# A change to a kernel

A Trainium2 kernel in Tile for eight cores. Each change is traced through the code before it is run; then its result is given, and at the end why.

## The inputs

From the reference program:

~~~python
D_MODEL = 1024
BATCH = 1
SEQ = 256
DEPTH = 2
DEC_BATCH = 1
DEC_SEQ = 512
PAST_LEN = 128
N_MEM = 256
HY_WIDTH = 512
HY_CONV = 3
HY_EMB = 33
HY_BANDS = (HY_EMB - 1) // 2
HY_ORDER = 64
HY_DECAY_TARGET = 1e-2
HY_FAST_PCT = 0.3
HY_SLOW_PCT = 1.5
SSM_WIDTH = 512
SSM_HEAD_DIM = 64
SSM_HEADS = SSM_WIDTH // SSM_HEAD_DIM
SSM_GROUPS = 2
SSM_STATE = 128
SSM_CONV = 5
SSM_CHUNK = 128
BC_WIDTH = SSM_GROUPS * SSM_STATE
XBC_WIDTH = SSM_WIDTH + 2 * BC_WIDTH
MIX_WIDTH = HY_WIDTH + SSM_WIDTH
IN_WIDTH = 3 * HY_WIDTH + SSM_WIDTH + XBC_WIDTH + 2 * SSM_HEADS
XA_HEADS = 4
XA_HEAD_DIM = D_MODEL // XA_HEADS
D_FF = 4 * D_MODEL
EPS = 1e-5
kernel_name = "hyena_ssd_parallel_encoder"
f32 = jnp.float32
~~~

The reference program's inputs, by name, type and shape, before any split over the cores:

~~~text
x_prompt: bfloat16 [1, 256, 1024]
x_sample: bfloat16 [1, 512, 1024]
mem_prompt: bfloat16 [1, 256, 1024]
mem_sample: bfloat16 [1, 256, 1024]
norm_mix: bfloat16 [2, 1024]
w_in: bfloat16 [2, 1024, 3088]
hy_conv_w: bfloat16 [2, 3, 1536]
hy_conv_b: bfloat16 [2, 1536]
hy_fw1: bfloat16 [2, 33, 64]
hy_fb1: bfloat16 [2, 64]
hy_fw2: bfloat16 [2, 64, 64]
hy_fb2: bfloat16 [2, 64]
hy_fw3: bfloat16 [2, 64, 1024]
hy_fb3: bfloat16 [2, 1024]
hy_sin_freq: bfloat16 [2, 64]
hy_bias: bfloat16 [2, 512]
hy_norm: bfloat16 [2, 512]
ssm_conv_w: bfloat16 [2, 5, 1024]
ssm_conv_b: bfloat16 [2, 1024]
ssm_dt_bias: bfloat16 [2, 2, 8]
ssm_A_log: bfloat16 [2, 2, 8]
ssm_D: bfloat16 [2, 8]
ssm_norm: bfloat16 [2, 512]
w_out: bfloat16 [2, 1024, 1024]
norm_xattn: bfloat16 [2, 1024]
norm_mem: bfloat16 [2, 1024]
w_q: bfloat16 [2, 1024, 1024]
w_kv: bfloat16 [2, 1024, 2048]
w_o: bfloat16 [2, 1024, 1024]
norm_mlp: bfloat16 [2, 1024]
w_up: bfloat16 [2, 1024, 4096]
w_down: bfloat16 [2, 4096, 1024]
norm_final: bfloat16 [1024]
~~~

## The kernel

This version passes the check below. Parts that the changes do not touch are left out, as marked.

~~~python
import math
import numpy as np
import concourse.bass as bass
import concourse.tile as tile
from concourse import mybir
BF = mybir.dt.bfloat16
HF = mybir.dt.float16
FR = mybir.dt.float32r
F32 = mybir.dt.float32
ALU = mybir.AluOpType
AF = mybir.ActivationFunctionType
AX = mybir.AxisListType
# ... lines 13 to 25 left out
def _tables():
# ... lines 27 to 32 left out
    for L in (512, 256):
# ... lines 34 to 40 left out
        db = d.copy()
        db[0] = 0.0
        dec.append(np.stack([d, db], axis=1)[order])
        ks = np.concatenate([np.arange(0, L, 2), np.arange(1, L, 2)])
        ang = math.pi * (ks[:, None] + 0.5) * (np.arange(H)[None, :] + 0.5) / L
        for m in (np.cos(ang) + np.sin(ang), np.cos(ang) - np.sin(ang)):
            fwd.append(m.T.reshape(H // 128, 128, L).transpose(1, 0, 2).reshape(128, -1))
            inv.append(m.reshape(L // 128, 128, H).transpose(1, 0, 2).reshape(128, -1))
        wk = (ks + 0.5) * math.pi / L / 2
        tp.append(((np.cos(wk) + np.sin(wk)) / (4 * L)).reshape(-1, 128).T)
        tm.append(((np.cos(wk) - np.sin(wk)) / (4 * L)).reshape(-1, 128).T)
    feats = np.concatenate(feats, axis=1).astype(np.float32)
    hi = _bf16(feats)
    t["feats"] = np.concatenate([hi, _bf16(feats - hi)], axis=0)
# ... lines 55 to 58 left out
    for r in range(8):
        rows = []
        for d in dec:
            L = d.shape[0]
            rows.append(d[:, :, 64 * r:64 * r + 64].reshape(L // 128, 128, 128).transpose(1, 0, 2).reshape(128, -1))
# ... lines 64 to 82 left out
def kernel(tc, ins, outs):
# ... lines 84 to 90 left out
    pools = [tc.sbuf_pool(name="const", bufs=1), tc.sbuf_pool(name="w16", bufs=4), tc.sbuf_pool(name="wl", bufs=1),
             tc.sbuf_pool(name="work", bufs=1), tc.sbuf_pool(name="rot", bufs=2), tc.psum_pool(name="ps", bufs=8)]
    entered = [p.__enter__() for p in pools]
    ET = mybir.EngineType
    try:
        with tc.manual_schedule(engines={ET.PE, ET.Activation, ET.DVE, ET.SP}):
            _body(tc, nc, ins, outs, D, *entered)
    finally:
        for p in reversed(pools):
            p.__exit__(None, None, None)
def _body(tc, nc, ins, outs, D, cp, wp16, wl, wk, rt, pp):
    V, S, G, PE = nc.vector, nc.scalar, nc.gpsimd, nc.tensor
# ... lines 103 to 109 stand in the diff
               hT=9344, sb=15488, rv=21632, rl=27776, on=30848, scr=45696,
               wdt_t=9344, wdt_f=10368, sc_t=10624, crow=14464, feats=11520, junk=17536, junk2=18048, zf=28032, dtr=53376, rbm=6144, wdt_g=10368, ma2=26240, mb2=28288, wdt16=11008, rdg=21120)
    def ar(shape, dt, name, bufs=1):
        return wk.tile(shape, dt, name=name, tag="ar_" + name, offset=OFF[name], bufs=bufs)
    def dbg(name, ap):
        if DBG is not None:
            DBG(nc, name, ap)
    def ps(dt=F32):
        return pp.tile([128, 512 if dt == F32 else 1024], dt, name="ps", tag="ps")
# ... lines 119 to 132 left out
    def bc(ap, shape):
        return ap.to_broadcast(shape)
    fw1 = cp.tile([66, 2, 64], BF, name="fw1")
    for a in range(2):
        S.dma_start(out=fw1[33 * a:33 * a + 33], in_=ins["hy_fw1"].rearrange("l e o -> e l o"))
    fcol = cp.tile([128, 3], BF, name="fcol")
    for i, n in enumerate(("hy_fb1", "hy_fb2", "hy_sin_freq")):
        S.dma_start(out=fcol[:, i:i + 1], in_=ins[n].rearrange("l o -> (l o)").unsqueeze(1))
    tab(SILU)
    feats = ar([66, 768], BF, "feats")
    G.dma_start(out=feats[:], in_=D["feats"][:, :])
    fw2 = cp.tile([128, 128], BF, name="fw2")
    V.memset(fw2[:], 0.0)
    for l in range(2):
        G.dma_start(out=fw2[64 * l:64 * l + 64, 64 * l:64 * l + 64], in_=ins["hy_fw2"][l])
    xrow = [wp16.tile([128, 4, 1024], BF, name="w8", tag="w8") for _ in range(2)]
    memr = wp16.tile([128, 4, 1024], BF, name="w8", tag="w8")
    xsv = ins["x_sample"][0].rearrange("(j p) f -> p j f", p=128)
    xpv = ins["x_prompt"][0].rearrange("(j p) f -> p j f", p=128)
    cst = cp.tile([128, 6, 128], BF, name="cst")
    SY.dma_start(out=cst[:], in_=D["cst"].rearrange("p (a b) -> p a b", a=6))
    ident, negf, negb, halfm, meanm, ones = (cst[:, i, :] for i in range(6))
    for j in range(4):
        SY.dma_start(out=xrow[0][:, j], in_=xsv[:, j])
    prow = cp.tile([96, 128], BF, name="prow")
# ... lines 158 to 166 stand in the diff
        return i
    WCOL = ((256, 2048 + 512), (320, 1024), (128, 2048), (192, 512), (0, 1536), (64, 0))
    def load_win(l, cols=range(6), w=None):
        w = w or wl.tile([128, 8, 384], BF, name="win")
        src = ins["w_in"][l].rearrange("(k p) f -> p k f", p=128)
        for i in cols:
            col, base = WCOL[i]
            wdma(w[:, :, col:col + 64], src[:, :, bass.ds(off + base, 64)])
        return w
    def load_wkv(l):
        w = wl.tile([128, 8, 2, 128], BF, name="wkv")
        src = ins["w_kv"][l].rearrange("(k p) (a f) -> p k a f", p=128, a=2)
        for a in range(2):
            wdma(w[:, :, a, :], src[:, :, a, bass.ds(pid * 128, 128)])
        return w
    def load_sq(name, l):
        w = [wp16.tile([128, 4, 1024], BF, name="w8", tag="w8") for _ in range(2)]
        if name == "w_out":
            s0 = ins["w_out"][l, 512:1024, :].rearrange("(r p) f -> p r f", p=64)
            s1 = ins["w_out"][l, 0:512, :].rearrange("(r p) f -> p r f", p=64)
            for q in range(2):
                wdma(w[q][0:64], s0[:, 4 * q:4 * q + 4])
                wdma(w[q][64:128], s1[:, 4 * q:4 * q + 4])
        else:
            src = ins[name][l].rearrange("(k p) f -> p k f", p=128)
            for q in range(4):
                wdma(w[q // 2][:, 2 * (q % 2):2 * (q % 2) + 2], src[:, 2 * q:2 * q + 2])
        return w
    def load_mlp(l):
        wm = wl.tile([128, 8192], BF, name="WM", tag="WM")
        u = wm[:, 0:4096].rearrange("p (k f) -> p k f", k=8)
        src = ins["w_up"][l].rearrange("(k p) f -> p k f", p=128)
        for q in range(2):
            wdma(u[:, 4 * q:4 * q + 4], src[:, 4 * q:4 * q + 4])
        d = wm[:, 4096:8192].rearrange("p (k f) -> p k f", k=4)
        src = ins["w_down"][l].rearrange("(k p) f -> p k f", p=128)
        for q in range(2):
            wdma(d[:, 2 * q:2 * q + 2], src[:, 2 * q:2 * q + 2])
        return u, d
    win = load_win(0, (0, 1))
# ... lines 207 to 209 left out
    SY.dma_start(out=fw3[:], in_=ins["hy_fw3"].rearrange("l o (d c) -> (l o) d c", d=2)[:, :, bass.ds(off, 64)])
    brow = cp.tile([1, 4, 64], BF, name="brow")
    SY.dma_start(out=brow[:], in_=ins["hy_fb3"].rearrange("l (d c) -> (l d) c", d=2)[:, bass.ds(off, 64)].unsqueeze(0))
    hbrow = cp.tile([1, 2, 64], BF, name="hbrow")
    SY.dma_start(out=hbrow[:], in_=ins["hy_bias"][:, bass.ds(off, 64)].unsqueeze(0))
    wdt16 = ar([128, 2, 8, 2], BF, "wdt16")
    for l in range(2):
        for d in range(2):
            SY.dma_start(out=wdt16[:, l, :, d:d + 1], in_=ins["w_in"][l].rearrange("(k p) f -> p k f", p=128)[:, :, bass.ds(pid + (3072 + 8 * d), 1)])
    srow = cp.tile([1, 10], BF, name="srow")
    for i, n in enumerate(("ssm_dt_bias", "ssm_A_log")):
        SY.dma_start(out=srow[:, 4 * i:4 * i + 4], in_=ins[n].rearrange("l d h -> (l d) h")[:, bass.ds(pid, 1)].rearrange("a o -> o a"))
    SY.dma_start(out=srow[:, 8:10], in_=ins["ssm_D"][:, bass.ds(pid, 1)].rearrange("a o -> o a"))
    load_win(0, (2, 3), win)
    crow = ar([12, 3, 128], BF, "crow")
    V.memset(crow[:], 0.0)
    cw = ins["hy_conv_w"].rearrange("l t (g c) -> (l t) g c", g=3)
# ... lines 227 to 235 left out
    G.dma_start(out=trif[:], in_=D["trif"].rearrange("p (a b) -> p a b", a=3))
# ... lines 237 to 258 left out
    wkv = load_wkv(0)
    for i, n in enumerate(("mem_sample", "mem_prompt")):
        wdma(memr[:, 2 * i:2 * i + 2], ins[n][0].rearrange("(j p) f -> p j f", p=128))
# ... lines 262 to 267 left out
    identh = cp.tile([128, 128], HF, name="identh")
# ... lines 269 to 275 left out
    def mk_winr(eng, g):
        eng.tensor_tensor(winr[:, :, g * 128:(g + 1) * 128], win[:, :, g * 128:(g + 1) * 128], bc(nmix[0].unsqueeze(2), [128, 8, 128]), ALU.mult)
    xT = ar([128, 8, 768], FR, "xT")
    rss = cp.tile([128, 10], F32, name="rss")
    junk = ar([128, 1024], BF, "junk")
    rb = ar([128, 768], F32, "rb")
    rbm = ar([128, 512], F32, "rbm")
    def x_in(J, eng):
        src = xrow[J // 4][:, J % 4]
        p_ = ps(BF)
        for k in range(8):
            PE.transpose(p_[:, k * 128:(k + 1) * 128], src[:, k * 128:(k + 1) * 128], ident)
        eng(xT[:, :, J * 128:(J + 1) * 128], p_[:].rearrange("p (k r) -> p k r", k=8))
    def x_sq(J):
        S.activation(junk[:], xrow[J // 4][:, J % 4], AF.Square, accum_out=rss[:, J:J + 1])
    def rowbc(cols, dst):
        n = len(cols)
        p = ps()
        for i, J in enumerate(cols):
            rdg = ar([128, 128], F32, "rdg", bufs=6)
            V.tensor_scalar(rdg[:], identf[:], rss[:, J:J + 1], None, ALU.mult)
            PE.matmul(p[:, i * 128:(i + 1) * 128], onesf, rdg[:], start=True, stop=True)
        S.copy(dst, p[:, 0:n * 128])
    nxa = [prm[:, 16 + 8 * l:24 + 8 * l] for l in range(2)]
    nmem = [prm[:, 32 + 8 * l:40 + 8 * l] for l in range(2)]
    nmlp = [prm[:, 48 + 8 * l:56 + 8 * l] for l in range(2)]
    nfin = prm[:, 64:72]
    nout = [prm[:, 72 + 8 * l:80 + 8 * l] for l in range(2)]
    scl = cp.tile([128, 10], F32, name="scl")
    negA = cp.tile([128, 4], F32, name="negA")
    wdt = cp.tile([128, 2, 8, 4], HF, name="wdt")
# ... lines 307 to 309 left out
    def params_to_columns():
        p_ = ps(BF)
# ... lines 312 to 314 left out
        V.tensor_copy(cbias[0:64].rearrange("p l g -> p g l"), cprm[0:64, :, 10:12])
        V.tensor_copy(cbias[64:128].rearrange("p l g -> p g l"), cprm[64:128, :, 6:8])
    def gains_to_columns():
        p_ = ps(BF)
        PE.transpose(p_[:, 0:88], prow[0:88, :], ident[0:88, 0:88])
        V.tensor_copy(prm[:, 16:88], p_[:, 16:88])
    def scalars_to_columns():
# ... lines 322 to 329 stand in the diff
        V.tensor_copy(wdt[:, :, :, 0:2], wdtf[:])
        V.tensor_tensor(wdt[:, :, :, 2:4], wdtf[:], wdt[:, :, :, 0:2], ALU.subtract)
    def stat(sq, n, mat, out):
        p = ps()
        for k in range(8):
            PE.matmul(p[:, 0:n], mat, sq[:, k], start=(k == 0), stop=(k == 7))
        S.activation(out, p[:, 0:n], AF.Ln, bias=epsT[:, 0:1])
        S.activation(out, out, AF.Exp, scale=-0.5)
    def normed(h, gain):
        sq = rt.tile([128, 8, 48], BF, name="sqh")
        S.activation(sq[:], x[:, :, h, :], AF.Square)
        xw = rt.tile([128, 8, 48], F32, name="xwh", bufs=1)
        V.tensor_tensor(xw[:], x[:, :, h, :], bc(gain.unsqueeze(2), [128, 8, 48]), ALU.mult)
        r = rt.tile([128, 48], F32, name="rh")
        stat(sq, 48, meanm, r[:])
        u = rt.tile([128, 8, 48], HF, name="uh")
# ... lines 346 to 352 stand in the diff
    def make_diag(l, eng):
        lo, hi = slice(0, 64), slice(64, 128)
        for g in (2, 1, 0):
            n = (10, 5, 0)[g]
            if g:
                eng.tensor_tensor(dg[lo, n:n + 5, lo], bc(ident[lo, lo].unsqueeze(1), [64, 5, 64]), bc(cprm[lo, g, 5 * l:5 * l + 5].unsqueeze(2), [64, 5, 64]), ALU.mult)
                n += 1
            eng.tensor_tensor(dg[hi, n:n + 3, hi], bc(ident[hi, hi].unsqueeze(1), [64, 3, 64]), bc(cprm[hi, g, 3 * l:3 * l + 3].unsqueeze(2), [64, 3, 64]), ALU.mult)
# ... lines 361 to 373 left out
    def filter_net(get):
        V.tensor_scalar(frs[:], fcol[:, 2:3], 1.0 / (2 * math.pi), None, ALU.mult)
        V.tensor_tensor(fbs[:], fcol[:, 0:2], bc(frs[:], [128, 2]), ALU.mult)
        G.tensor_copy(fw2f[:], fw2[:])
# ... lines 378 to 380 left out
        def lin(st):
            for o0, w in ((0, 512), (512, 256)):
                p_ = ps()
                sl = slice(o0, o0 + w)
# ... lines 385 to 388 left out
                if st:
                    S.activation(y[:, sl], p_[:, 0:w], AF.Identity, bias=fbs[:, st:st + 1], scale=frs[:, 0:1])
                else:
                    V.tensor_scalar(y[:, sl], p_[:, 0:w], frs[:, 0:1], fbs[:, st:st + 1], ALU.mult, ALU.add)
                eng = V if st else G
                eng.tensor_scalar(k[:, sl], y[:, sl], MAGIC, MAGIC, ALU.add, ALU.subtract)
                eng.tensor_tensor(y[:, sl], y[:, sl], k[:, sl], ALU.subtract)
        def sin(st):
            for o0, w in ((0, 512), (512, 256)):
                sl = slice(o0, o0 + w)
                S.activation((h2 if st else h1)[:, sl], y[:, sl], AF.Sin, scale=2 * 3.1415925)
        return lin, sin
    def spectra(l, get):
        hp = l == 0
# ... lines 403 to 405 left out
        pmf = d6(get(768, F32)) if hp else None
        pmh = d6(get(768, HF))
        pml = d6(get(768, HF)) if hp else None
        ta, tb, td, te = (base[:, 256 * i:256 * i + 256].rearrange("p (f c) -> p f c", f=4) for i in range(4))
        def part_a():
            f3 = fw3f[64 * l:64 * l + 64]
            for t0, nt in ((0, 4), (4, 2)):
                p = ps()
                PE.matmul(p[:, 0:nt * 128], ones[0:1, :], bc(brow[:, 2 * l:2 * l + 2, :].rearrange("p d c -> p (d c)").unsqueeze(1), [1, nt, 128]), start=True, stop=False)
# ... lines 415 to 418 left out
        def taps(eng):
            dst = pmf if hp else pmh
            eng.tensor_tensor(pms[:, :, 0, :], hd[:, :, 0, :], hd[:, :, 1, :], ALU.add)
            eng.tensor_tensor(pms[:, :, 1, :], hd[:, :, 0, :], hd[:, :, 1, :], ALU.subtract)
            for a, b, h in ((0, 0, 2), (4, 4, 1)):
                for o, op in ((0, ALU.add), (h, ALU.subtract)):
                    eng.tensor_tensor(dst[:, a + o:a + o + h], pms[:, a:a + h], pms[:, a + h:a + 2 * h], op)
            if hp:
                S.copy(pmh, pmf)
                eng.tensor_tensor(pml, pmf, pmh, ALU.subtract)
        KR = wl.tile([128, 6, 64], F32, name="KR")
        KS = wl.tile([128, 6, 64], F32, name="KS")
        def part_b(which):
            for m, t0, nt in ((fws, 0, 4), (fwp, 4, 2))[which:which + 1]:
                hh = nt // 2
                pa, pb = ps(), ps()
                for a, pt in ((0, pa), (1, pb)):
                    for f in range(nt):
                        o = t0 + hh * ((f >= hh) ^ a)
                        terms = [(0, pmh, t) for t in range(hh)]
                        if hp:
                            terms += [(0, pml, t) for t in range(hh)] + [(1, pmh, t) for t in range(hh)]
                        for i, (c, v, t) in enumerate(terms):
# ... lines 442 to 444 left out
                tp = bc(theta[:, t0:t0 + nt].unsqueeze(2), [128, nt, 64])
                tm = bc(theta[:, 6 + t0:6 + t0 + nt].unsqueeze(2), [128, nt, 64])
# ... lines 447 to 450 left out
                V.tensor_tensor(KR[:, t0:t0 + nt], ta[:, 0:nt], tb[:, 0:nt], ALU.add)
                V.tensor_tensor(KS[:, t0:t0 + nt], td[:, 0:nt], te[:, 0:nt], ALU.subtract)
            return KR, KS
        return part_a, taps, part_b
    memT = cp.tile([128, 8, 512], BF, name="memT")
    def mem_prep():
        junk2 = ar([128, 1024], BF, "junk2")
        for J in range(4):
            S.activation(junk2[:], memr[:, J], AF.Square, accum_out=rss[:, 6 + J:7 + J])
        G.tensor_scalar(rss[:, 6:10], rss[:, 6:10], 1.0 / 1024, EPS, ALU.mult, ALU.add)
        G.tensor_tensor(rss[:, 6:10], rss[:, 6:10], mhalf[:, 0:4], ALU.pow)
        yield
        for J in range(4):
            p_ = ps(BF)
            for k in range(8):
                PE.transpose(p_[:, k * 128:(k + 1) * 128], memr[:, J, k * 128:(k + 1) * 128], ident)
            S.copy(memT[:, :, J * 128:(J + 1) * 128], p_[:].rearrange("p (k r) -> p k r", k=8))
        rowbc(range(6, 10), rbm[:])
# ... lines 469 to 496 stand in the diff
        def send():
            xchg(K, kk[:], "main", repeat=AG)
            xchg(Vt, vvt[:], "main", repeat=AG)
            return K, Vt
        yield send
    x = cp.tile([128, 8, 2, 48], F32, name="x")
    def final(h):
        u = normed(h, nfin)
        p = ps(HF)
        for k in range(8):
            PE.transpose(p[0:48, k * 128:(k + 1) * 128], u[:, k], identh[:])
        on = ar([48, 1024], BF, "on", bufs=2)
        S.copy(on[:], p[0:48, :])
# ... lines 510 to 512 left out
        S.dma_start(out=outs[0][0].rearrange("(r h c) f -> h c r f", r=8, h=2)[h], in_=oe[32:48])
# ... lines 514 to 520 left out
    def half_in(l, h, E, P, dtr):
        e = E[h]
        p = ps()
        for k in range(8):
            PE.matmul(p[0:4, 0:384], wdt[:, l, k], e[:, :, k, :], start=(k == 0), stop=(k == 7))
        pv = p[0:4, 0:384].rearrange("p (r c) -> p r c", r=8)
        V.tensor_copy(dtr[:, 0:512].rearrange("p (r h c) -> p r h c", r=8, h=2)[:, :, h, :], pv[:, :, 0:32])
        V.tensor_copy(dtr[:, 512:768].rearrange("p (r h c) -> p r h c", r=8, h=2)[:, :, h, :], pv[:, :, 32:48])
        for g in (2, 1, 0):
            p = ps()
            for k in range(8):
                PE.matmul(p[:, 0:384], win[:, k, g * 128:(g + 1) * 128], e[:, :, k, :], start=(k == 0), stop=(k == 7))
            pv = p[:, 0:384].rearrange("p (r c) -> p r c", r=8)
            V.tensor_copy(P[:, g, 2:514].rearrange("p (r h c) -> p r h c", r=8, h=2)[:, :, h, :], pv[:, :, 0:32])
            S.copy(P[:, g, 518:774].rearrange("p (r h c) -> p r h c", r=8, h=2)[:, :, h, :], pv[:, :, 32:48])
    mhalf = cp.tile([128, 8], F32, name="mhalf")
    G.memset(mhalf[:], -0.5)
    scr = scratch(0)
    keep = cp.tile([128, 12], F32, name="keep")
    G.memset(keep[:], 1.0)
    for i in (0, 4, 6, 8):
        G.memset(keep[:, i:i + 1], 0.0)
    flin, fsin = filter_net(scr)
    P = new_P()
    vc = V.tensor_copy
    def warm(n, rhs):
        p = ps()
        for i in range(n):
            PE.matmul(p[:], ident, rhs, start=(i == 0), stop=(i == n - 1))
    flin(0)
    for J in range(6):
        x_in(J, S.copy if J == 5 else vc)
# ... lines 553 to 555 left out
        if J == 1:
            p_ = ps(BF)
# ... lines 558 to 566 left out
    for l in range(2):
        hp = l == 0
        Pf = P[:].bitcast(F32)
        def proj(g):
            for c0, n, o in ((0, 512, 2), (512, 256, 518)):
                p = ps()
                for k in range(8):
                    PE.matmul(p[:, 0:n], winr[:, k, g * 128:(g + 1) * 128], xT[:, k, c0:c0 + n], start=(k == 0), stop=(k == 7))
                yield p, g, c0, n, o
        def pev(items):
            for p, g, c0, n, o in items:
                V.tensor_tensor(P[:, g, o:o + n], p[:, 0:n], rb[:, c0:c0 + n], ALU.mult)
# ... lines 579 to 588 left out
        zz = ar([128, 768], F32, "zz")
        xs = ar([64, 768], F32, "xs")
        x0 = ar([128, 768], F32, "x0")
        gs = ar([64, 768], F32, "gs")
# ... lines 593 to 689 left out
        def w_add():
            V.tensor_tensor(Wv4, Wv4, Wd[:, 0:512].rearrange("p (j f) -> p j f", j=4), ALU.add)
            V.tensor_tensor(Wv2, Wv2, Wd[:, 512:768].rearrange("p (j f) -> p j f", j=2), ALU.add)
        zf = ar([128, 768], F32, "zf")
        zrh = ar([128, 6, 64], HF, "zrh")
        zrl = ar([128, 6, 64], HF, "zrl")
# ... lines 696 to 701 left out
        def z_rows():
            p = ps()
            for J in range(6):
                PE.transpose(p[:, J * 64:(J + 1) * 64], zf[64:128, J * 128:(J + 1) * 128], identf[64:128, 64:128])
            zh = zrh[:].rearrange("p j c -> p (j c)")
            S.copy(zh, p[:, 0:384])
            if hp:
                V.tensor_tensor(zrl[:].rearrange("p j c -> p (j c)"), p[:, 0:384], zh, ALU.subtract)
# ... lines 710 to 712 left out
        def zdft(i):
            m, _, t0, nt, L, w, o_, c0 = segs[i]
            hh = nt // 2
            p = ps()
            zps.append(p)
            for a in range(2):
                for f in range(nt):
                    o = (a * nt + f) * 64
                    b = t0 + hh * ((f >= hh) ^ a)
                    terms = [(0, zrh, t) for t in range(hh)]
                    if hp:
                        terms += [(0, zrl, t) for t in range(hh)] + [(1, zrh, t) for t in range(hh)]
                    for j, (c, v, t) in enumerate(terms):
                        PE.matmul(p[:, o:o + 64], m[c][:, a, t, f * 128:(f + 1) * 128], v[:, b + t], start=(j == 0), stop=(j == len(terms) - 1))
        def spectral(i):
# ... lines 728 to 731 left out
            pv = zps[i][:, 0:2 * n].rearrange("p (a n) -> p a n", a=2)
# ... lines 733 to 758 left out
        def hy_out(i, p2):
            _, m, t0, nt, L, w, o_, c0 = segs[i]
            n2 = L // 2
            yo = ybuf[64:128].rearrange("p s (h c) -> p s h c", h=2)[:, :, :, o_:o_ + w]
            ye = ar([128, 512], F32, "yt")
            h = slice(64, 128)
            S.copy(ye[h, 0:n2], p2[h, 0:n2])
            yy = ar([128, 512], F32, "yt2")
            V.tensor_tensor(yy[h, 0:n2], ye[h, 0:n2], p2[h, n2:L], ALU.add)
            V.tensor_tensor(yy[h, L - 1:n2 - 1:-1], ye[h, 0:n2], p2[h, n2:L], ALU.subtract)
            V.tensor_tensor(yo, hv(yy[h, 0:L]), hv(x0[h, c0:c0 + L]), ALU.mult)
        def silu_xs():
            for p, n, o in c1:
                S.activation(xs[:, o:o + n], p[0:64, 0:n], AF.Silu, bias=cbias[0:64, l, 1:2])
        def silu_gate():
            S.activation(gs[:, 0:512], Pf[0:64, 0, 2:514], AF.Silu)
            S.activation(gs[:, 512:768], Pf[0:64, 0, 518:774], AF.Silu)
        xs16 = ar([128, 768], HF, "xs16")
        xsr = ar([128, 6, 64], HF, "xsr")
        def xs_rows():
            G.tensor_copy(xs16[0:64], xs[:])
            p = ps(HF)
            for J in range(6):
                PE.transpose(p[:, J * 64:(J + 1) * 64], xs16[0:64, J * 128:(J + 1) * 128], identh[0:64, 0:64])
            V.tensor_copy(xsr[:].rearrange("p j c -> p (j c)"), p[:, 0:384])
        Bt = ar([128, 768], HF, "Bt")
        Ct = ar([128, 768], HF, "Ct")
        if hp:
            gv = V.partition_id()
            pidg = gv // 4
        def bc_heads():
            for hh in range(2):
                for q in range(2):
                    cq = slice(384 * q, 384 * q + 384)
                    rq = slice(64 * q, 64 * q + 64)
                    V.tensor_copy(Bt[64 * hh:64 * hh + 64, cq], BCe[rq, bass.ds(pidg * 2 + hh, 1), :].rearrange("p o f -> p (o f)"))
                    V.tensor_copy(Ct[64 * hh:64 * hh + 64, cq], BCe[rq, bass.ds(pidg * 2 + 4 + hh, 1), :].rearrange("p o f -> p (o f)"))
        M = W
        def g_mm(J):
            n, b0, lo = (512, 0, J * 128) if J < 4 else (256, 512, 512 + (J - 4) * 128)
            p = ps()
            PE.matmul(p[:, 0:n], Bt[:, lo:lo + 128], Ct[:, b0:b0 + n], start=True, stop=True)
# ... lines 801 to 804 left out
        def ssm_mm(j0, nt, L):
            p = ps()
            for t in range(nt):
                PE.matmul(p[0:64, 0:L], xsr[:, j0 + t], M[:, wof(j0 + t):wof(j0 + t) + L], start=(t == 0), stop=(t == nt - 1))
            return p
        def ssm_out(p, L, o, w):
            c0 = 0 if o == 0 else 512
            yt = ar([128, 512], F32, "yt2")
# ... lines 813 to 880 stand in the diff
            cums = dt_sums(xb, ax)
            tab(SILU)
            conv(2, ev3)
            xchg(BCe[:], BCm[:], "main", repeat=AG)
            csb, csT = dt_cums(*cums)
            conv(1, ev2)
            silu_xs()
            z_fold()
            z_rows()
# ... lines 890 to 892 left out
            KR, KS = KRS
            zdft(0)
            zdft(1)
            w_mats(0, csb, csT)
            w_mats(1, csb, csT)
            xs_rows()
        if not hp:
            s0, s1 = spectral(0), spectral(1)
            Y0 = next(s0)
            bc_heads()
            w_add()
            pg = [g_mm(J) for J in range(3)]
            g_w(0, pg[0])
            next(s0)
            p0 = inverse(0, Y0)
            Y1 = next(s1)
            g_w(1, pg[1])
            next(s1)
            pg += [g_mm(J) for J in range(3, 6)]
        p1 = inverse(1, Y1)
# ... lines 913 to 922 stand in the diff
        dbg("ybuf%d" % l, ybuf)
# ... lines 924 to 992 stand in the diff
        Pm = ar([96, 4, 256], HF, "Pm")
        mx = wk.tile([96, 4], F32, name="mx")
# ... lines 995 to 1004 stand in the diff
                    t = (2 * hq + hh) * 2 + kk
                    PE.matmul(o, qTs[:, t], K[:, t, 0:256], start=(kk == 0), stop=False)
                    PE.matmul(o, qTp[:, t], K[:, t, 256:512], start=False, stop=(kk == 1))
            hs = slice(2 * hq, 2 * hq + 2)
            V.tensor_reduce(mx[:, hs], p[0:96].rearrange("p (a b) -> p a b", a=2), AX.X, ALU.max, negate=True)
            for hh in range(2):
                h4 = 2 * hq + hh
                S.activation(Pm[:, h4], p[0:96, hh * 256:(hh + 1) * 256], AF.Exp, bias=mx[:, h4:h4 + 1], accum_out=sm[:, h4:h4 + 1])
        for hq in range(2):
            hs = slice(2 * hq, 2 * hq + 2)
            V.reciprocal(rs[:, hs], sm[:, hs])
            pT = ps(HF)
            for hh in range(2):
                h4 = 2 * hq + hh
                V.tensor_scalar(Pm[:, h4], Pm[:, h4], rs[:, h4:h4 + 1], None, ALU.mult)
                for kk in range(2):
                    i = hh * 2 + kk
                    PE.transpose(pT[:, i * 96:(i + 1) * 96], Pm[:, h4, kk * 128:(kk + 1) * 128], identh[0:96, 0:96])
            V.tensor_copy(PT[:, 4 * hq:4 * hq + 4].rearrange("p a b -> p (a b)"), pT[:, 0:384])
        oT = ar([128, 8, 96], HF, "oT")
        for q in range(2):
            p = ps()
            for c in range(4):
                ct = 4 * q + c
                h4 = ct // 2
                for kk in range(2):
                    PE.matmul(p[:, c * 96:c * 96 + 64], Vt[:, ct, kk * 128:(kk + 1) * 128], PT[:, 2 * h4 + kk, 0:64], start=(kk == 0), stop=(kk == 1))
                for kk in range(2):
                    PE.matmul(p[:, c * 96 + 64:c * 96 + 96], Vt[:, ct, 256 + kk * 128:256 + (kk + 1) * 128], PT[:, 2 * h4 + kk, 64:96], start=(kk == 0), stop=(kk == 1))
            ov = oT[:, 4 * q:4 * q + 4].rearrange("p m (h c) -> p m h c", h=2)
# ... lines 1035 to 1052 stand in the diff
                p = ps()
                for k in range(8):
# ... lines 1055 to 1061 stand in the diff
            for m in range(4):
                p = ps()
                for f in range(4):
                    PE.matmul(p[:, 0:384], wdn[:, f, (4 * q + m) * 128:(4 * q + m + 1) * 128], hT[:, f], start=(f == 0), stop=(f == 3))
                if m % 2:
                    S.copy(sb[:, :, m, :], p[:, 0:384].rearrange("p (s c) -> p s c", s=8))
                else:
                    V.tensor_copy(sb[:, :, m, :], p[:, 0:384].rearrange("p (s c) -> p s c", s=8))
            rv = ar([128, 8, 192], HF, "rv", bufs=2)
            xchg(rv[:], sb[:].rearrange("p s m c -> p s (m c)"), "main", rearrange=A2A)
            return rv
        def reduce(rv, h, q):
            p = ps()
            for r in range(8):
                PE.matmul(p[:, 0:192], identh[:], rv[:, r], start=(r == 0), stop=(r == 7))
# ... lines 1077 to 1082 stand in the diff
        reduce(rv00, 0, 0)
        reduce(rv01, 0, 1)
        rv10 = down(hT1, 0)
        E0 = after(0)
        rv11 = down(hT1, 1)
        if l == 0:
            make_diag(1, V)
# ... lines 1090 to 1098 left out
        E1 = after(1)
        dbg("xmlp%d" % l, x)
        if l == 0:
            E.append(E1)
            kv = kv_send()
            KRS = sp1[2](0)
            sp1[2](1)
            wup, wdn = load_mlp(1)
            wo = load_sq("w_o", 1)
~~~

## The check

Each version is built for the chip and then run in the instruction-level simulator with its race detector on. The run must end, and the outputs must be finite and agree with the reference within bounds. A version can fail by a data race, a semaphore race, a deadlock, NaN or inf, wrong values, a read of memory that it has not written, or a refusal by the build. The simulator fills memory that was never written with NaN and refuses most reads of bytes that still belong to an earlier tile. Tile gives a tile its slot at its first write; tiles of one tag take their slots in the order in which the code first writes them, while other ready work may be reordered; a deadlock over slots is found when the kernel is built.

## Change 1, to the kernel above

~~~diff
--- before.py
+++ after.py
@@ -103,7 +103,7 @@
     SY = nc.sync
     pid = SY.partition_id()
     OFF = dict(P=0, W=9344, Wd=14976, BCe=21120, BCm=27264, vv=28032, xT=31104, E=33408,
-               zz=16512, xs=34176, x0=37248, gs=40320, Bt=43392, Ct=44928, zrh=46464, zrl=47232, xsr=48000, xs16=48768,
+               zz=16512, xs=34176, x0=37248, gs=40320, Bt=43392, Ct=44928, zrh=16512, zrl=17280, xsr=48000, xs16=48768,
                ma=50304, mb=52352, Y=52352, yt=54400, yt2=22144, Y2=24192, rb=55680, kvk=56448, kvv=58496, wkvh=0, wkvl=4096,
                ybuf=14976, yr=18048, ysq=9344, yw=10880, ynh=13952, ynl=15488, xsq=21120, xwf=22656, xwh=25728, xwl=27264,
                qTs=31104, qTp=34176, Pm=37248, PT=39296, oT=40832,
@@ -158,9 +158,11 @@
     SY.dma_start(out=prow[0:16], in_=ins["norm_mix"].rearrange("l (k p) -> (l k) p", p=128))
     pid = SY.partition_id()
     off = pid * 64
-    wdma_hist = []
-    def wdma(out, in_, depth=3):
+    wdma_hist, hold, up_last = [], [], []
+    def wdma(out, in_, depth=2):
         i = SY.dma_start(out=out, in_=in_)
+        if hold:
+            tc.add_manual_dep(i.ins, hold.pop(), mybir.DependencyInfo(mybir.DependencyClass.Sync, mybir.DependencyReason.DATA), reason="after the gather")
         if len(wdma_hist) >= depth:
             tc.add_manual_dep(i.ins, wdma_hist[-depth], mybir.DependencyInfo(mybir.DependencyClass.Sync, mybir.DependencyReason.DATA), reason="throttle")
         wdma_hist.append(i.ins.name)
@@ -322,8 +324,6 @@
         p_ = ps()
         PE.matmul(p_[:, 0:10], ones[0:1, :], srow[:], start=True, stop=True)
         V.tensor_copy(scl[:], p_[:, 0:10])
-        S.activation(negA[:], scl[:, 4:8], AF.Exp)
-        V.tensor_scalar(negA[:], negA[:], -1.0, None, ALU.mult)
         wdtf = ar([128, 2, 8, 2], F32, "wdt_f")
         V.tensor_tensor(wdtf[:, 0], wdt16[:, 0], bc(nmix[0].unsqueeze(2), [128, 8, 2]), ALU.mult)
         V.tensor_copy(wdtf[:, 1], wdt16[:, 1])
@@ -346,7 +346,8 @@
         V.tensor_tensor(u[:], xw[:], bc(r[:].unsqueeze(1), [128, 8, 48]), ALU.mult)
         return u
     def norm_gather(h, gain):
-        u = normed(h, gain)
+        return gather(normed(h, gain))
+    def gather(u):
         e = ar([128, 8, 8, 48], HF, "E", bufs=2)
         xchg(e[:].rearrange("p r k c -> p r (k c)"), u[:].rearrange("p k c -> p (k c)"), "main", repeat=AG)
         return e
@@ -469,28 +470,36 @@
         yield
     def kv_part(l, wkv):
         hp = l == 0
-        wh = ar([128, 8, 256], HF, "wkvh")
         wf = wkv[:].rearrange("p k a f -> p k (a f)")
-        (G if hp else V).tensor_tensor(wh[:], wf, bc(nmem[l].unsqueeze(2), [128, 8, 256]), ALU.mult)
         if hp:
-            wlo = ar([128, 8, 128], HF, "wkvl")
-            for k in range(8):
-                V.scalar_tensor_tensor(wlo[:, k], wkv[:, k, 0, :], nmem[l][:, k:k + 1], wh[:, k, 0:128], ALU.mult, ALU.subtract)
+            t = wp16.tile([128, 4, 1024], BF, name="w8", tag="w8")
+            t = t[:].rearrange("p a b -> p (a b)").bitcast(HF)
+            wh = t[:, 0:2048].rearrange("p (k f) -> p k f", k=8)
+            wlo = t[:, 2048:3072].rearrange("p (k f) -> p k f", k=8)
+            G.tensor_tensor(wh, wf, bc(nmem[l].unsqueeze(2), [128, 8, 256]), ALU.mult)
+            tf = t[:, 3072:4096].bitcast(F32).rearrange("p (k f) -> p k f", k=4)
+            for k in range(0, 8, 4):
+                G.tensor_tensor(tf, wkv[:, k:k + 4, 0, :], bc(nmem[l][:, k:k + 4].unsqueeze(2), [128, 4, 128]), ALU.mult)
+                G.tensor_tensor(wlo[:, k:k + 4], tf, wh[:, k:k + 4, 0:128], ALU.subtract)
+        else:
+            wh = ar([128, 8, 256], HF, "wkvh")
+            V.tensor_tensor(wh[:], wf, bc(nmem[l].unsqueeze(2), [128, 8, 256]), ALU.mult)
         yield
         kdt = FR if hp else HF
         kk = ar([128, 512], kdt, "kvk")
-        p = ps()
+        pk = ps()
         ws = [wh[:, k, 0:128] for k in range(8)] + ([wlo[:, k] for k in range(8)] if hp else [])
         for i, w in enumerate(ws):
-            PE.matmul(p[:], w, memT[:, i % 8], start=(i == 0), stop=(i == len(ws) - 1))
-        V.tensor_tensor(kk[:], p[:], rbm[:], ALU.mult)
+            PE.matmul(pk[:], w, memT[:, i % 8], start=(i == 0), stop=(i == len(ws) - 1))
         vvt = ar([128, 512], HF, "kvv")
-        p = ps()
+        pv = ps()
         for mt in range(4):
             for k in range(8):
-                PE.matmul(p[:, mt * 128:(mt + 1) * 128], memT[:, k, mt * 128:(mt + 1) * 128], wh[:, k, 128:256], start=(k == 0), stop=(k == 7))
+                PE.matmul(pv[:, mt * 128:(mt + 1) * 128], memT[:, k, mt * 128:(mt + 1) * 128], wh[:, k, 128:256], start=(k == 0), stop=(k == 7))
+        yield
+        V.tensor_tensor(kk[:], pk[:], rbm[:], ALU.mult)
         for mt in range(4):
-            S.activation(vvt[:, mt * 128:(mt + 1) * 128], p[:, mt * 128:(mt + 1) * 128], AF.Copy, scale=rss[:, 6 + mt:7 + mt])
+            S.activation(vvt[:, mt * 128:(mt + 1) * 128], pv[:, mt * 128:(mt + 1) * 128], AF.Copy, scale=rss[:, 6 + mt:7 + mt])
         kvt = wl.tile([128, 12288], BF, name="KV", tag="KV")
         K = kvt[:, 0:8192 if hp else 4096].bitcast(kdt).rearrange("p (r f) -> p r f", r=8)
         Vt = kvt[:, 8192:12288].bitcast(HF).rearrange("p (r f) -> p r f", r=8)
@@ -813,68 +822,76 @@
             V.scalar_tensor_tensor(yt[0:64, 0:L], xs[:, c0:c0 + L], scl[0:64, 8 + l:9 + l], p[0:64, 0:L], ALU.mult, ALU.add)
             V.tensor_tensor(ybuf[0:64].rearrange("p s (h c) -> p s h c", h=2)[:, :, :, o:o + w], hv(yt[0:64, 0:L]), hv(gs[:, c0:c0 + L]), ALU.mult)
         if hp:
-            i2 = list(proj(2))
+            g2 = proj(2)
+            i2 = [next(g2)]
             rowbc(range(0, 4), rb[:, 0:512])
             rowbc(range(4, 6), rb[:, 512:768])
+            i2 += list(g2)
+            flin(1)
             params_to_columns()
             make_diag(0, G)
             mk_winr(G, 0)
+            pev(i2)
+            fsin(1)
             scalars_to_columns()
-            pev(i2)
-            flin(1)
-            fsin(1)
             i1 = list(proj(1))
             tab(LNEXP)
+            S.activation(negA[:], scl[:, 4:8], AF.Exp)
             xb, ax = dt_rows()
+            V.tensor_scalar(negA[:], negA[:], -1.0, None, ALU.mult)
             pev(i1)
             cums = dt_sums(xb, ax)
             tab(SILU)
             conv(2, ev3)
             xchg(BCe[:], BCm[:], "main", repeat=AG)
+            wout = load_sq("w_out", 0)
+            win = load_win(1)
             V.tensor_copy(fw3f[:], fw3[:].rearrange("p d c -> p (d c)"))
             spec_a, spec_taps, spec_b = spectra(0, scr)
             spec_a()
+            spec_taps(V)
             csb, csT = dt_cums(*cums)
+            mg = mem_prep()
+            next(mg)
             conv(1, ev2)
             z_fold()
+            KR, KS = spec_b(0)
+            z_rows()
+            zdft(0)
             i0 = list(proj(0))
-            spec_taps(V)
             silu_xs()
             pev(i0)
-            z_rows()
             silu_gate()
+            spec_b(1)
+            zdft(1)
             conv(0, ev1)
             tab(LNEXP)
-            mg = mem_prep()
-            next(mg)
-            zdft(0)
-            KR, KS = spec_b(0)
+            gains_to_columns()
+            kvg = kv_part(0, wkv)
+            next(kvg)
+            wkv = load_wkv(1)
+            wup, wdn = load_mlp(0)
             w_mats(0, csb, csT)
             bc_heads()
-            xs_rows()
             s0, s1 = spectral(0), spectral(1)
             Y0 = next(s0)
-            spec_b(1)
-            zdft(1)
             w_mats(1, csb, csT)
-            gains_to_columns()
+            xs_rows()
             p_ = ps(BF)
             for k in range(8):
                 PE.transpose(p_[:, k * 96:(k + 1) * 96], xr[0:96, k * 128:(k + 1) * 128], ident[0:96, 0:96])
+            Y1 = next(s1)
             next(s0)
-            Y1 = next(s1)
+            w_add()
             S.copy(x[:].rearrange("p k h r -> p k (h r)"), p_[:, 0:768].rearrange("p (k r) -> p k r", k=8))
-            w_add()
             pg = [g_mm(J) for J in range(3)]
             next(s1)
             p0 = inverse(0, Y0)
-            next(mg)
             g_w(0, pg[0])
             g_w(1, pg[1])
             pg += [g_mm(J) for J in range(3, 6)]
-            kvg = kv_part(0, wkv)
-            next(kvg)
-            kv0 = lambda: next(kvg)
+            next(mg)
+            wq = load_sq("w_q", 0)
         else:
             half_in(1, 1, E, P, dtr)
             xb, ax = dt_rows()
@@ -913,10 +930,10 @@
         g_w(2, pg[2])
         g_w(3, pg[3])
         pe0 = ssm_mm(0, 4, 512)
-        hy_out(0, p0)
         g_w(4, pg[4])
         g_w(5, pg[5])
         pe1 = ssm_mm(4, 2, 256)
+        hy_out(0, p0)
         hy_out(1, p1)
         ssm_out(pe0, 512, 0, 32)
         ssm_out(pe1, 256, 32, 16)
@@ -924,69 +941,62 @@
         yr = ar([128, 8, 96], F32, "yr")
         xchg(yr[:], ybuf[:], "main", rearrange=A2A)
         if l == 0:
-            wout = load_sq("w_out", 0)
-            wq = load_sq("w_q", 0)
-            kv = kv0()()
+            next(kvg)
             wo = load_sq("w_o", 0)
-            wup, wdn = load_mlp(0)
         ysq = ar([128, 8, 96], BF, "ysq")
         S.activation(ysq[:], yr[:], AF.Square)
         yw = ar([128, 8, 96], F32, "yw")
         V.tensor_tensor(yw[:], yr[:], bc(nout[l].unsqueeze(2), [128, 8, 96]), ALU.mult)
         ry = wk.tile([128, 96], F32, name="ry")
         stat(ysq, 96, halfm, ry[:])
-        def hilo(name, src, mul=None):
-            hi = ar([128, 8, 96], HF, name + "h")
-            if not hp:
-                V.tensor_tensor(hi[:], src, mul, ALU.mult)
-                return [hi]
-            lo = ar([128, 8, 96], HF, name + "l")
-            for q in range(2):
-                s = slice(4 * q, 4 * q + 4)
-                V.tensor_tensor(src[:, s], src[:, s], mul[:, s], ALU.mult)
-                S.copy(hi[:, s], src[:, s])
-                V.tensor_tensor(lo[:, s], src[:, s], hi[:, s], ALU.subtract)
-            return [hi, lo]
-        def dense(wt, acts):
+        if l == 0:
+            kv = next(kvg)()
+        xf = x[:].rearrange("p k h c -> p k (h c)")
+        ryb = bc(ry[:].unsqueeze(1), [128, 4, 96])
+        ynh = ar([128, 8, 96], HF, "ynh")
+        ynl = ar([128, 8, 96], HF, "ynl")
+        for q in range(2):
+            s = slice(4 * q, 4 * q + 4)
+            V.tensor_tensor(ynh[:, s], yw[:, s], ryb, ALU.mult)
+            if hp:
+                V.tensor_tensor(yw[:, s], yw[:, s], ryb, ALU.mult)
+                V.tensor_tensor(ynl[:, s], yw[:, s], ynh[:, s], ALU.subtract)
+        def dense(wt, acts, hook=None):
             for q in range(2):
                 p = ps()
                 for m in range(4):
-                    for i, act in enumerate(acts):
-                        for k in range(8):
-                            PE.matmul(p[:, m * 96:(m + 1) * 96], wt[k // 4][:, k % 4, (4 * q + m) * 128:(4 * q + m + 1) * 128], act[:, k], start=(k + i == 0), stop=(k == 7 and i == len(acts) - 1))
+                    todo = [(act, k) for kq in range(2) for act in acts for k in range(4 * kq, 4 * kq + 4)]
+                    for i, (act, k) in enumerate(todo):
+                        PE.matmul(p[:, m * 96:(m + 1) * 96], wt[k // 4][:, k % 4, (4 * q + m) * 128:(4 * q + m + 1) * 128], act[:, k], start=(i == 0), stop=(i == len(todo) - 1))
+                    if hook and (q, m) == (0, 1):
+                        hook()
                 yield q, p
-        xf = x[:].rearrange("p k h c -> p k (h c)")
-        def resid(gen):
-            for q, p in gen:
-                xq = xf[:, 4 * q:4 * q + 4]
-                V.tensor_tensor(xq, xq, p[:, 0:384].rearrange("p (m c) -> p m c", m=4), ALU.add)
-        yn = hilo("yn", yw[:], bc(ry[:].unsqueeze(1), [128, 8, 96]))
-        resid(dense(wout, yn))
-        dbg("xmix%d" % l, x)
+        def resid(q, p):
+            xq = xf[:, 4 * q:4 * q + 4]
+            V.tensor_tensor(xq, xq, p[:, 0:384].rearrange("p (m c) -> p m c", m=4), ALU.add)
         xsq = ar([128, 8, 96], BF, "xsq")
-        xwf = ar([128, 8, 96], F32, "xwf")
         xwh = ar([128, 8, 96], HF, "xwh")
         xwl = ar([128, 8, 96], HF, "xwl")
         nx16 = wk.tile([128, 8], F32, name="nx16")
         V.tensor_scalar(nx16[:], nxa[l], 1.0 / 16, None, ALU.mult)
-        for q in range(2):
-            s = slice(4 * q, 4 * q + 4)
-            nb_ = bc(nx16[:, s].unsqueeze(2), [128, 4, 96])
-            V.tensor_tensor((xwf if hp else xwh)[:, s], xf[:, s], nb_, ALU.mult)
-            if hp:
-                S.copy(xwh[:, s], xwf[:, s])
-                V.tensor_tensor(xwl[:, s], xwf[:, s], xwh[:, s], ALU.subtract)
-            S.activation(xsq[:, s], xf[:, s], AF.Square)
-        rx = wk.tile([128, 96], F32, name="rx")
-        stat(xsq, 96, meanm, rx[:])
-        rxv = rx[:].rearrange("p (h c) -> p h c", h=2)
-        K, Vt = kv
         qdt = FR if hp else HF
         qTs = ar([128, 8, 96], qdt, "qTs")
         qTp = ar([128, 8, 96], qdt, "qTp")
         V.memset(qTs[:, :, 64:96].bitcast(F32) if hp else qTs[:, :, 64:96], 0.0)
         V.memset(qTp[:, :, 0:64].bitcast(F32) if hp else qTp[:, :, 0:64], 0.0)
-        for q, p in dense(wq, [xwh, xwl] if hp else [xwh]):
+        for q, p in dense(wout, [ynh, ynl] if hp else [ynh]):
+            resid(q, p)
+            s = slice(4 * q, 4 * q + 4)
+            V.tensor_tensor(xwh[:, s], xf[:, s], bc(nx16[:, s].unsqueeze(2), [128, 4, 96]), ALU.mult)
+            S.activation(xsq[:, s], xf[:, s], AF.Square)
+            if hp:
+                for k in range(4 * q, 4 * q + 4):
+                    V.scalar_tensor_tensor(xwl[:, k], xf[:, k], nx16[:, k:k + 1], xwh[:, k], ALU.mult, ALU.subtract)
+        dbg("xmix%d" % l, x)
+        rx = wk.tile([128, 96], F32, name="rx")
+        rxv = rx[:].rearrange("p (h c) -> p h c", h=2)
+        K, Vt = kv
+        for q, p in dense(wq, [xwh, xwl] if hp else [xwh], lambda: stat(xsq, 96, meanm, rx[:])):
             pv = p[:, 0:384].rearrange("p (m h c) -> p m h c", m=4, h=2)
             V.tensor_tensor(qTs[:, 4 * q:4 * q + 4, 0:64].rearrange("p m (h c) -> p m h c", h=2), pv[:, :, :, 0:32], bc(rxv[:, :, 0:32].unsqueeze(1), [128, 4, 2, 32]), ALU.mult)
             V.tensor_tensor(qTp[:, 4 * q:4 * q + 4, 64:96].rearrange("p m (h c) -> p m h c", h=2), pv[:, :, :, 32:48], bc(rxv[:, :, 32:48].unsqueeze(1), [128, 4, 2, 16]), ALU.mult)
@@ -995,10 +1005,8 @@
         sm = wk.tile([96, 4], F32, name="sm")
         rs = wk.tile([96, 4], F32, name="rs")
         PT = ar([128, 8, 96], HF, "PT")
-        sps = []
         for hq in range(2):
             p = ps()
-            sps.append(p)
             for hh in range(2):
                 o = p[0:96, hh * 256:(hh + 1) * 256]
                 for kk in range(2):
@@ -1035,18 +1043,27 @@
             pv = p[:, 0:384].rearrange("p (m c) -> p m c", m=4)
             V.tensor_copy(ov[:, :, :, 0:32], pv[:, :, 0:64].rearrange("p m (h c) -> p m h c", h=2))
             S.copy(ov[:, :, :, 32:48], pv[:, :, 64:96].rearrange("p m (h c) -> p m h c", h=2))
-        resid(dense(wo, [oT]))
+        xsm = ar([128, 8, 96], BF, "xsq")
+        xwm = ar([128, 8, 96], F32, "xwf")
+        for q, p in dense(wo, [oT]):
+            resid(q, p)
+            s = slice(4 * q, 4 * q + 4)
+            S.activation(xsm[:, s], xf[:, s], AF.Square)
+            V.tensor_tensor(xwm[:, s], xf[:, s], bc(nmlp[l][:, s].unsqueeze(2), [128, 4, 96]), ALU.mult)
         dbg("xatt%d" % l, x)
-        if l == 0:
-            win = load_win(1)
-            wkv = load_wkv(1)
-        E2 = [norm_gather(h, nmlp[l]) for h in range(2)]
+        rm = wk.tile([128, 96], F32, name="rm")
+        stat(xsm, 96, meanm, rm[:])
+        E2 = []
+        for h in range(2):
+            u = rt.tile([128, 8, 48], HF, name="uh")
+            V.tensor_tensor(u[:], xwm[:, :, 48 * h:48 * h + 48], bc(rm[:, 48 * h:48 * h + 48].unsqueeze(1), [128, 8, 48]), ALU.mult)
+            E2.append(gather(u))
         if l == 0:
             kvg = kv_part(1, wkv)
             next(kvg)
+            next(kvg)
             kv_send = next(kvg)
             wout = load_sq("w_out", 1)
-            wq = load_sq("w_q", 1)
         def up(h):
             hT = ar([128, 4, 384], HF, "hT", bufs=2)
             for m in range(4):
@@ -1055,7 +1072,7 @@
                     PE.matmul(p[:, 0:384], wup[:, k, m * 128:(m + 1) * 128], E2[h][:, :, k, :], start=(k == 0), stop=(k == 7))
                 rl = ar([128, 384], F32, "rl", bufs=2)
                 S.activation(rl[:], p[:, 0:384], AF.Relu)
-                V.tensor_tensor(hT[:, m], rl[:], rl[:], ALU.mult)
+                up_last.append(V.tensor_tensor(hT[:, m], rl[:], rl[:], ALU.mult).ins.name)
             return hT
         def down(hT, q):
             sb = ar([128, 8, 4, 48], HF, "sb", bufs=2)
@@ -1077,6 +1094,9 @@
             V.tensor_tensor(x[:, 4 * q:4 * q + 4, h, :], x[:, 4 * q:4 * q + 4, h, :], p[:, 0:192].rearrange("p (m c) -> p m c", m=4), ALU.add)
         after = (lambda h: norm_gather(h, nmix[1])) if l == 0 else (lambda h: final(h))
         hT0 = up(0)
+        if l == 0:
+            hold.append(up_last[-1])
+            wq = load_sq("w_q", 1)
         rv00 = down(hT0, 0)
         rv01 = down(hT0, 1)
         hT1 = up(1)
~~~

### Trace

1. Hunks in order.
- `OFF`: `zrh`/`zrl` go from 46464/47232 to 16512/17280.
- `wdma`: depth 2 and an optional `hold` dependency.
- `scalars_to_columns`: loses the two `negA` lines. `gather` is split from `norm_gather`.
- `kv_part`: layer 0 puts `wh`, `wlo`, `tf` into a `w8` tile, and a second yield is added.
- Layer-0 body: reordered, with weight loads moved earlier. The tail moves `hy_out(0, p0)` later.
- Attention: `hilo` is inlined, `dense` gains a hook, and the norm products are interleaved.
- `xsm`, `xwm`, `rm` replace two calls of `normed`.
- `up_last` and `hold` delay `w_q` of layer 1.

2. Bytes of `zrh`/`zrl`. Each is 6*64*2 = 768 bytes, so they fill 16512..17280..18048. gives their bytes; `zz` (768 F32) fills 16512..19584 and `Wd` fills 14976..16512. Does a live `zz` lie under them? In layer 0 `z_fold()` precedes `z_rows()`, and both `zdft` calls precede `w_mats(0, csb, csT)`; layer 1 has the same order. The bodies of `z_fold` and `w_mats` are left out, but no printed line reads `zz` after the fold. `xT` fills 31104..55680 and is read until `i0 = list(proj(0))`. The old address lay inside it; the new one does not, so `z_rows` may now come before that projection.

3. `mem_prep` moves before `conv(1, ev2)`. `junk2` is 2048 bytes, 18048..20096, overlapping `zz`. If `conv(2, ev3)` wrote `zz`, ScalarE would wait for a release that comes later. By `WCOL`, group 2 is BC with the third Hyena projection, while group 1 carries ssm x with the second. The product in `zz` therefore needs group 1. The evacuation lines are left out; on this reading `junk2` is finished before `zz` begins. It also starts exactly where `zrl` ends.

4. Writes into the old `xT` area: `silu_xs()` (34176) and `conv(0, ev1)`, which by `WCOL` yields `x0` (37248), still follow `list(proj(0))`. `xs_rows` and `bc_heads` come after `spec_b(1)`.

5. `w8` slots, four of them. The xrow tiles and `memr` hold three. `w_out` takes the fourth and one xrow slot, and kv tile `t` takes the other. `w_q` needs two: `memr`'s slot, freed by the transposes in `next(mg)`, which stand just before it, and a second that frees when `t` or `w_out` ends. Does this close a cycle? SP may stall on `w_q`'s second half, but `t`'s last reads are the matmuls of the following `next(kvg)`. Those need `memT` and GpSimd results, nothing behind SP. `w_o` then waits for the `w_out` readers, whose input is the `yr` exchange issued earlier. Strict rotation gives only the same kinds of waits. No cycle.

6. `win` has one buffer. `win = load_win(1)` waits for the readers of layer 0; `mk_winr(G, 0)` is traced earlier, so the closure still sees the old tile. `wkv = load_wkv(1)` follows the first `next(kvg)`, and every `wkv` read sits before that yield; the generator holds its own parameter. `load_mlp(0)` comes after `spec_b(1)`.

7. The kv tile itself has 4096 half elements: `wh` 0..2048, `wlo` 2048..3072, and `tf` 3072..4096, which is 512 F32 = 4*128. The loop runs k=0 and k=4, and `tf` is reused with tracked dependencies. GpSimd touches only SBUF, as the Trainium skill's PSUM page requires. `nmem[0]` is `prm[:, 32:40]`, and `gains_to_columns()` now stands before it.

8. Generator stages. Layer 0 calls `next(kvg)` three times and then the send; layer 1 calls it twice and then `kv_send = next(kvg)`. `mem_prep` ends with a yield, so its second `next` does not raise. `rbm` (6144..8192) lies over `P`, whose last printed use, `conv(0, ev1)`, comes earlier. `kvk` at 56448 lies over `rb`, last read by `pev(i0)` before it.

9. `negA`: the Exp is after `scalars_to_columns`, and the negation after `dt_rows()`. Does `dt_rows` read it unnegated? Its lines are left out; its outputs `xb, ax` pass to `dt_sums`, which follows the negation. No printed line shows an early read.

10. `Y1 = next(s1)` now precedes the second `next(s0)`. If both segments shared `ma`/`mb`, VectorE could wait on itself. `OFF` has a second set: `Y2=24192`, `ma2=26240`, `mb2=28288`, 2048 bytes apart. `Y` equals `mb` in address, and the earlier version already ran `s1` while `Y0` was unread, so a shared `mb` would have stalled it. The spectral body is left out; separate sets fit the printed facts.

11. PSUM, eight banks taken as they become free. Around `i0`: `c1` two, `zps[0]` one, `i0` two, leaving three for others. At the tail `p0` and `pg[2]`..`pg[5]` make five; the `memT` transposes cycle through the other three, drained by `S.copy`. `p1` makes six. `g_w(2)` and `g_w(3)` free two before `pe0`; `g_w(4)` and `g_w(5)` precede `pe1`, and both hy_out calls follow. It fits. Strict rotation would bring the `rowbc` bank back onto `p0`; the printed rule fixes write order, not a round-robin of slots.

12. Attention. `ynh` ends at 15488, where `ynl` begins. In the loop, q=0 and q=1 each write `ynh` before `yw` is multiplied in place, so hi and lo agree. `dense` with two acts gives 16 terms, start at i=0 and stop at 15; with one act it gives 8. The hook issues `stat` after two closed groups and into its own bank, and both halves of `xsq` are complete. `rx` is read only after `yield`, hence after the hook. `xwl` takes `nx16[:, k:k+1]`, an F32 [128,1] scalar, which is legal on VectorE.

13. `xsm` reuses `xsq`'s slot after `stat` has read it. `xwm` at 22656..25728 ends before `xwh`. `rv` at 21632 is first written after both gathers. `hold` gets the name of the last `up(0)` instruction; `w_q` waits on it, and it depends on nothing behind that load in SP's queue.

14. No fault follows from the printed lines. The riskiest new access is `zrh` under `zz`; it is closed by `z_fold()` standing before `z_rows()`. What remains is in left-out bodies: spectral's buffers, `negA` in `dt_rows`, and bank pressure. The forecast is a pass.

Verdict before the run: it passes the check (chance of passing: 74 in 100).

### Result

The version passed the check.

## Why change 1 passed

A near version deadlocked:

~~~text
concourse.bass_interp.DeadlockException: Deadlock detected!
Tile xs_352 (needed by I-692, InstActivation from kernel.py::781) is waiting for a slot of tag 'ar_xs' of pool 'work' (bufs=1); live tiles on the bytes of that tag's free slots: xT_212.
Tile wkv_827 (needed by I-828, InstDMACopy from kernel.py::163) is waiting for a slot of tag 'wkv' (without tag= or offset=, a tile's tag is its name) of pool 'wl' (bufs=1); all of that tag's slots are held by wkv_197.
If the tiles on a line above must be live at the same time, raise bufs= for their tag or give some of them another tag.
[cut]
~~~

From that version to this one:

~~~diff
--- before.py
+++ after.py
@@ -104,5 +104,5 @@
     pid = SY.partition_id()
     OFF = dict(P=0, W=9344, Wd=14976, BCe=21120, BCm=27264, vv=28032, xT=31104, E=33408,
-               zz=16512, xs=34176, x0=37248, gs=40320, Bt=43392, Ct=44928, zrh=46464, zrl=47232, xsr=48000, xs16=48768,
+               zz=16512, xs=34176, x0=37248, gs=40320, Bt=43392, Ct=44928, zrh=16512, zrl=17280, xsr=48000, xs16=48768,
                ma=50304, mb=52352, Y=52352, yt=54400, yt2=22144, Y2=24192, rb=55680, kvk=56448, kvv=58496, wkvh=0, wkvl=4096,
                ybuf=14976, yr=18048, ysq=9344, yw=10880, ynh=13952, ynl=15488, xsq=21120, xwf=22656, xwh=25728, xwl=27264,
@@ -857,8 +857,8 @@
             z_fold()
             KR, KS = spec_b(0)
-            silu_xs()
             z_rows()
             zdft(0)
             i0 = list(proj(0))
+            silu_xs()
             pev(i0)
             silu_gate()
~~~

It holds because every write into the bytes of `xT` now comes where no read of `xT` depends on it. `xT` fills 31104 to 55680 and its last reads are the matmuls of `i0 = list(proj(0))`. On PE these follow `zdft(0)`, which needs `zrh` from `z_rows`, and `z_rows` fills `zrh` with a ScalarE copy.

The near version broke this in two places. `silu_xs()` stood ahead of `z_rows()`. Its write of `xs` (34176, inside `xT`) waited on ScalarE for the release of `xT`, the copy stood behind it, `zdft(0)` waited for the copy, and `proj(0)` waited behind `zdft(0)`. The message names that wait: `xs_352` against live `xT_212`. Its `zrh` at 46464 also lay inside `xT`, so the copy would have closed the same ring even with `silu_xs` moved (that half alone is not run).

Here `zrh=16512, zrl=17280` lie outside `xT`, and `silu_xs()` follows `list(proj(0))`. The `wkv_827` line is likely a consequence: readers of `wkv_197` need `nmem`, filled by `gains_to_columns()`, traced after the ring.

The deciding rule comes from the slot rule stated under the check and from the message: a tile's first write waits while its bytes belong to a live tile.

On a chip. No chip run of this version is shown, and a pass in the simulator leaves that open.

The trace in hindsight. The forecast was right. Step 2 decided it: the old address "lay inside it; the new one does not", recounted as 46464 between 31104 and 55680. Step 4 supplied the other half, `silu_xs` after `list(proj(0))`; its list leaves out `silu_gate`, whose `gs` at 40320 also lies in `xT` and also follows that call. Step 14 ranks `zz` as the riskiest overlap, while the near run shows the ring through `xT`. Steps 3, 9 and 10 rested on left-out bodies (the convolution evacuations, `dt_rows`, `spectral`), and step 11 partly on an unprinted bank order. The pass settles those doubts for the simulator.

To carry over. When work is moved ahead of the last reads of a large tile whose bytes later tiles share by offset, check for each moved first write whether those last reads stand, through any engine's queue, behind that write or its results.
